# A change to a kernel

A Trainium2 kernel in Tile for eight cores. Each change is traced through the code before it is run; then its result is given, and at the end why.

## The inputs

From the reference program:

~~~python
D_MODEL = 2048
BATCH = 1
SEQ = 256
DEPTH = 1
MEM_LEN = 256
D_FF = 256 * math.ceil(8 * D_MODEL / 3 / 256)
BRANCH_WIDTH = D_MODEL // 2
N_BRANCH = 3
CONV_WIDTH = BRANCH_WIDTH
CONV_K = 3
NSA_HEAD_DIM = 64
NSA_HEADS = BRANCH_WIDTH // NSA_HEAD_DIM
NSA_GROUPS = 4
NSA_HPG = NSA_HEADS // NSA_GROUPS
NSA_KV = NSA_GROUPS * NSA_HEAD_DIM
CMP_LEN = 32
CMP_STRIDE = 16
CMP_HIDDEN = 4 * NSA_HEAD_DIM
SLC_LEN = 64
SLC_TOP = 16
WIN = 512
Q_BLOCK = 128
MEM_HEADS = 4
MEM_HEAD_DIM = BRANCH_WIDTH // MEM_HEADS
EPS = 1e-6
NEG_INF = -1e30
FORCE_SCORE = 1e9
IN_SPLITS = (CONV_WIDTH, CONV_WIDTH, CONV_WIDTH,
             NSA_HEADS * NSA_HEAD_DIM,
             6 * NSA_KV,
             3 * NSA_HEADS,
             MEM_HEADS * MEM_HEAD_DIM,
             N_BRANCH * D_MODEL)
D_IN = sum(IN_SPLITS)
kernel_name = 'hybrid_conv_nsa_mem_macaron'
~~~

The reference program's inputs, by name, type and shape, before any split over the cores:

~~~text
x: bfloat16 [1, 256, 2048]
mem: bfloat16 [1, 256, 2048]
ffn1_norm: bfloat16 [1, 2048]
ffn1_w_gate: bfloat16 [1, 2048, 5632]
ffn1_w_up: bfloat16 [1, 2048, 5632]
ffn1_w_down: bfloat16 [1, 5632, 2048]
mix_norm: bfloat16 [1, 2048]
mem_norm: bfloat16 [1, 2048]
w_in: bfloat16 [1, 2048, 12848]
conv_w: bfloat16 [1, 3, 1024]
nsa_q_norm: bfloat16 [1, 64]
nsa_kc_norm: bfloat16 [1, 64]
nsa_ks_norm: bfloat16 [1, 64]
nsa_kw_norm: bfloat16 [1, 64]
cmp_pe_k: bfloat16 [1, 32, 64]
cmp_w1_k: bfloat16 [1, 2048, 256]
cmp_w2_k: bfloat16 [1, 256, 64]
cmp_pe_v: bfloat16 [1, 32, 64]
cmp_w1_v: bfloat16 [1, 2048, 256]
cmp_w2_v: bfloat16 [1, 256, 64]
w_mem_kv: bfloat16 [1, 2048, 2048]
mem_q_norm: bfloat16 [1, 256]
mem_k_norm: bfloat16 [1, 256]
w_branch: bfloat16 [1, 3, 1024, 2048]
w_o: bfloat16 [1, 2048, 2048]
ffn2_norm: bfloat16 [1, 2048]
ffn2_w_gate: bfloat16 [1, 2048, 5632]
ffn2_w_up: bfloat16 [1, 2048, 5632]
ffn2_w_down: bfloat16 [1, 5632, 2048]
~~~

## The kernel

This version passes the check below. Parts that the changes do not touch are left out, as marked.

~~~python
import concourse.bass as bass
from concourse import mybir
BF = mybir.dt.bfloat16
F16 = mybir.dt.float16
F32 = mybir.dt.float32
A = mybir.AluOpType
AF = mybir.ActivationFunctionType
AX = mybir.AxisListType
GROUPS = [list(range(8))]
ALL = ("core_a", "core_b", "hbm")
EPS = 1e-6
NEG = -1e30
DEPTH = 3
HS = 1.0 / 16.0
KORD = list(range(0, 16, 2)) + list(range(1, 16, 2))
def input_shard_spec():
    c2 = (None, None, ALL)
    return {
        "ffn1_w_gate": c2,
        "ffn1_w_up": c2,
        "ffn1_w_down": (None, ALL, None),
        "ffn2_w_gate": c2,
# ... lines 23 to 33 left out
def kernel(tc, ins, outs):
    nc = tc.nc
    pe, ve, se, gp, sy = nc.tensor, nc.vector, nc.scalar, nc.gpsimd, nc.sync
    out = outs[0]
    from contextlib import ExitStack
    with ExitStack() as st:
        p1 = st.enter_context(tc.sbuf_pool(name="p1", bufs=1))
        p2 = st.enter_context(tc.sbuf_pool(name="p2", bufs=2))
# ... lines 42 to 45 left out
        def S(shape, dt, tag, pool=p1):
            return pool.tile(shape, dt, name=tag, tag=tag)
        def ACC(shape, dt=F32):
            return pa.tile(shape, dt, name="acc", tag="acc")
        def TP(shape, dt=F32):
            return pt.tile(shape, dt, name="tp", tag="tp")
        class Carve:
            def __init__(self, t, off=0):
                self.t, self.off = t, off
# ... lines 55 to 70 left out
        def wait_on(i, on):
            tc.add_manual_dep(i.ins, on.ins.name, mybir.DependencyInfo(mybir.DependencyClass.Sync, mybir.DependencyReason.DATA),
                              reason="stream order")
        def issue(dst, src, depth=DEPTH, after=None):
            i = sy.dma_start(out=dst, in_=src)
            if after is not None:
                wait_on(i, after)
            if len(loads) >= depth:
                wait_on(i, loads[-depth])
            loads.append(i)
        pending = []
        def load(dst, src, depth=DEPTH):
            pending.append((dst, src, depth))
        def flow(n, after=None):
            for j in range(min(n, len(pending))):
                dst, src, depth = pending.pop(0)
                issue(dst, src, depth, after if j == 0 else None)
        xt = S([128, 2, 2048], BF, "xt")
        for a in range(2):
            for c in range(2):
                sy.dma_start(out=xt[:, a, c * 1024:(c + 1) * 1024], in_=ins["x"][0, a * 128:(a + 1) * 128, c * 1024:(c + 1) * 1024])
        vec = S([48, 128], BF, "vec")
        ve.memset(vec[:], 0.0)
        se.activation(S([48, 1], F32, "ld")[:], vec[:, 0:1], AF.Square)
        vec1 = S([16, 128], BF, "vec1")
        sy.dma_start(out=vec1[:], in_=ins["ffn1_norm"][0, :].rearrange("(k p) -> k p", p=128))
        V_MEM, V_MIX, V_F2, V_CONV, V_Q, V_KC, V_KS, V_KW, V_MQ, V_MK = 16, 32, 34, 36, 39, 40, 41, 42, 43, 45
        pid = nc.partition_id()
        grp = pid // 2
        hf = pid % 2
        def load_gu(tile_, gate, up, n0):
            for parts, n in ((((gate, 0, 352, 0), (up, 0, 352, 768)), n0), (((gate, 352, 704, 352),), 8), (((up, 352, 640, 1120),), 8),
                             (((up, 640, 704, 704),), 16)):
                for k in range(0, 16, n):
                    for w, c0, c1, o in parts:
                        load(tile_[:, k:k + n, o:o + c1 - c0],
                             w[0, k * 128:(k + n) * 128, c0:c1].rearrange("(k p) f -> p k f", p=128), 4 if n < 8 else DEPTH)
        wgu = S([128, 16, 1408], BF, "B")
        load_gu(wgu, ins["ffn1_w_gate"], ins["ffn1_w_up"], 4)
        flow(99)
        wd = S([128, 6, 2048], BF, "C")
        for j in range(5):
            load(wd[:, j, :], ins["ffn1_w_down"][0, j * 128:(j + 1) * 128, :])
        load(wd[0:64, 5, :], ins["ffn1_w_down"][0, 640:704, :])
        mt_ = S([128, 2, 2048], BF, "mt")
        for a in range(2):
            load(mt_[:, a, :], ins["mem"][0, a * 128:(a + 1) * 128, :])
        ew = S([128, 16 * 1408], BF, "E")
        wqkv = ew[:, 0:16 * 326].rearrange("p (k f) -> p k f", k=16)
        wbcu = ew[:, 16 * 326:16 * 710].rearrange("p (k f) -> p k f", k=16)
        wqm = ew[:, 16 * 710:16 * 966].rearrange("p (k f) -> p k f", k=16)
        wkm = ew[:, 16 * 966:16 * 1222].rearrange("p (k f) -> p k f", k=16)
        w1 = ew[0:64, 16 * 1222:16 * 1222 + 2048].rearrange("p (i l c) -> p i l c", i=2, l=32)
        win = ins["w_in"][0, :, :].rearrange("(k p) f -> p k f", p=128)
        wkv_src = ins["w_mem_kv"][0, :, :].rearrange("(k p) f -> p k f", p=128)
        for k in range(0, 16, 8):
            load(wkm[:, k:k + 8, :], wkv_src[:, k:k + 8, :])
        for k in range(0, 16, 8):
            load(wqkv[:, k:k + 8, 0:320], win[:, k:k + 8, bass.ds(3072 + pid * 320, 320)])
        load(wqkv[:, :, 320:326], win[:, :, bass.ds(5632 + pid * 6, 6)])
        for k in range(0, 16, 8):
            load(wqm[:, k:k + 8, :], win[:, k:k + 8, bass.ds(5680 + grp * 256, 256)])
        for i in (1, 2, 0):
            for k in range(0, 16, 8):
                load(wbcu[:, k:k + 8, i * 128:(i + 1) * 128], win[:, k:k + 8, bass.ds(i * 1024 + pid * 128, 128)])
        flow(12)
        wz = S([128, 512], BF, "sg", p2)
        ve.memset(wz[:], 0.0)
        def warm(n):
            ps = TP([128, 512])
            for _ in range(n):
                pe.matmul(ps[:], wz[:, 0:128], wz[:], start=True, stop=True)
        warm(11)
        id32 = S([128, 128], F32, "id32")
        gp.memset(id32[:], 0.0)
        gp.affine_select(out=id32[:], in_=id32[:], compare_op=A.not_equal, fill=1.0, base=0,
                         pattern=[[-1, 128]], channel_multiplier=1)
        mhalf = S([128, 8], F32, "mhalf")
        gp.memset(mhalf[:], -0.5)
        phalf = S([128, 8], F32, "phalf")
        gp.memset(phalf[:], 0.5)
        idb = S([128, 128], BF, "idb")
        id16 = S([128, 128], F16, "id16")
        ve.tensor_copy(idb[:], id32[:])
        ve.tensor_copy(id16[:], id32[:])
        id8 = S([128, 128], BF, "id8")
        ve.tensor_scalar_mul(id8[:], id32[:], 2.0 * HS)
        id2 = S([128, 128], BF, "id2")
        ve.tensor_scalar_mul(id2[:], id32[:], 2.0)
        ones32 = S([128, 128], F32, "ones32")
        ve.memset(ones32[:], 1.0)
        ones16 = S([128, 128], F16, "ones16")
        ve.memset(ones16[:], 1.0)
        onesb = S([128, 1], BF, "onesb")
        ve.memset(onesb[:], 1.0)
        def rpow(dst, src, n, half=mhalf):
            gp.tensor_tensor(dst, src, half[0:src.shape[0], 0:n], op=A.pow)
        def ms_of(ss, n, dim, tag):
            m = S([ss.shape[0], n], F32, tag)
            ve.tensor_scalar(m[:], ss, 1.0 / dim, EPS, op0=A.mult, op1=A.add)
            return m
        def sumsq(src, jk, eng, acc):
            if eng is se:
                se.activation(jk, src, AF.Square, accum_out=acc)
            else:
                ve.scalar_tensor_tensor(jk, src, 1.0, src, op0=A.mult, op1=A.mult, accum_out=acc)
        def prep_a(src, dst, tag):
            ss = S([128, 2, 3], F32, tag + "ss")
            ve.memset(ss[:], 0.0)
            jk = dst[:, :, :].rearrange("p k t -> p (k t)")
            for a, c0, c1, eng, i in ((0, 0, 1024, se, 0), (0, 1024, 2048, ve, 1), (1, 0, 1024, se, 0), (1, 1024, 1536, ve, 1), (1, 1536, 2048, se, 2)):
                sumsq(src[:, a, c0:c1], jk[:, a * 2048 + c0:a * 2048 + c1], eng, ss[:, a, i:i + 1])
            s2 = S([128, 2], F32, tag + "s2")
            ve.tensor_reduce(s2[:], ss[:], axis=AX.X, op=A.add)
            m = ms_of(s2[:], 2, 2048, tag + "ms")
            r = S([128, 2], F32, tag + "r")
            rpow(r[:], m[:], 2)
            return m, r
        def prep_d(r, tag):
            dg = S([128, 2, 128], F16, tag + "dg")
            for a in range(2):
                ve.tensor_scalar_mul(dg[:, a, :], id32[:], r[:, a:a + 1])
            return dg
        def prep_b(src, g, dst, dg, ks):
            for k in ks:
                ps = TP([128, 256])
                for a in range(2):
                    pe.matmul(ps[:, a * 128:(a + 1) * 128], src[:, a, k * 128:(k + 1) * 128], dg[:, a, :], start=True, stop=True)
                if k % 2 == 0:
                    ve.tensor_scalar_mul(dst[:, k, :], ps[:], g[:, k:k + 1])
                else:
                    se.activation(dst[:, k, :], ps[:], AF.Copy, scale=g[:, k:k + 1])
        h1 = S([128, 16, 256], F16, "hT")
        msx, rx = prep_a(xt, h1, "x")
        rmsx = S([128, 2], F32, "rmsx")
        rpow(rmsx[:], msx[:], 2, phalf)
        dgx = prep_d(rx, "x")
        pv = TP([128, 16], BF)
        pe.transpose(pv[:], vec1[:], idb[0:16, 0:16])
        vt1 = S([128, 16], F32, "vt1")
        ve.tensor_copy(vt1[:], pv[:])
        gp.memset(wd[64:128, 5, :], 0.0)
        def vrow(r, n, src):
            gp.dma_start(out=vec[r:r + n, :], in_=src)
        vrow(16, 16, ins["mem_norm"][0, :].rearrange("(k p) -> k p", p=128))
        vrow(32, 2, ins["mix_norm"][0, :].rearrange("(k p) -> k p", p=128))
        vrow(34, 2, ins["ffn2_norm"][0, :].rearrange("(k p) -> k p", p=128))
        vrow(36, 3, ins["conv_w"][0, :, :])
        for i, nm in enumerate(("nsa_q_norm", "nsa_kc_norm", "nsa_ks_norm", "nsa_kw_norm")):
            for d in range(2):
                gp.dma_start(out=vec[39 + i:40 + i, d * 64:(d + 1) * 64], in_=ins[nm][0:1, :])
        vrow(43, 2, ins["mem_q_norm"][0, :].rearrange("(k p) -> k p", p=128))
        vrow(45, 2, ins["mem_k_norm"][0, :].rearrange("(k p) -> k p", p=128))
        w2 = S([32, 2, 8, 64], BF, "w2")
        pes = S([32, 2, 64], BF, "pes")
        for i, sfx in enumerate(("k", "v")):
            gp.dma_start(out=pes[:, i, :], in_=ins["cmp_pe_" + sfx][0, :, :])
            gp.dma_start(out=w1[:, i, :, :], in_=ins["cmp_w1_" + sfx][0, :, :].rearrange("(l d) c -> d l c", d=64))
            gp.dma_start(out=w2[:, i, :, :], in_=ins["cmp_w2_" + sfx][0, :, :].rearrange("(r c) d -> c r d", c=32))
        msk = S([128, 128], BF, "msk")
        gp.memset(msk[:], 0.0)
        gp.affine_select(out=msk[:], in_=msk[:], compare_op=A.is_ge, fill=NEG, base=0,
                         pattern=[[-1, 128]], channel_multiplier=1)
        cmk = S([128, 2, 2, 16], BF, "cmk")
# ... lines 235 to 240 left out
        gp.memset(av[:], 1.0)
        gp.affine_select(out=av[:], in_=av[:], compare_op=A.is_ge, fill=0.0, base=-31,
                         pattern=[[128, 2]], channel_multiplier=1)
        def bcast_diag(cols):
            ds = []
            for a in range(2):
                d = S([128, 128], F32, "bdg", p2)
                ve.tensor_scalar_mul(d[:], id32[:], cols[:, a:a + 1])
                ds.append(d)
            return ds
        def bcast_row(ds, o):
            ps = TP([128, 256])
            for a in range(2):
                pe.matmul(ps[:, a * 128:(a + 1) * 128], ones32[:], ds[a][:], start=True, stop=True)
            se.copy(o[:], ps[:, 0:256])
        def bcast(cols, o):
            bcast_row(bcast_diag(cols), o)
        def mmk(ps, lf, rf, ks, first, last):
            for k in ks:
                i = pe.matmul(ps, lf(k), rf(k), start=(first and k == ks[0]), stop=(last and k == ks[-1]))
            return i
        allk = list(range(16))
        a2 = S([128, 5120], F16, "hidA")
        a2b = S([128, 5632], F16, "hidB")
        a2s = [a2[:, i * 2048:(i + 1) * 2048].rearrange("p (r t) -> p r t", r=8) for i in range(2)]
        a2d = [a2b[:, i * 2048:(i + 1) * 2048].rearrange("p (r t) -> p r t", r=8) for i in range(2)]
        hid1 = a2b[:, 4096:4096 + 1536].rearrange("p (j t) -> p j t", j=6)
        x1A = S([128, 8, 2, 256], F16, "x1A")
        stA = S([128, 8, 2], F32, "stA")
# ... lines 270 to 272 left out
        def token_rstd(stt, tag):
            tot = S([128, 2], F32, tag + "t")
            ve.tensor_reduce(tot[:], stt.rearrange("p r a -> p a r"), axis=AX.X, op=A.add)
            m = ms_of(tot[:], 2, 2048, tag + "m")
            r = S([128, 2], F32, tag)
            rpow(r[:], m[:], 2)
            return r
        with tc.collective(replica_groups=GROUPS, shared_outs=[a2d[0], a2d[1], x1A[:], stA[:], kvmA[:]], sems=6) as cc:
            pg, pu = {}, {}
            def hidden1(f):
                t = S([128, 256], F32, "sg", p2)
                se.activation(t[:], pg[f][:], AF.Tanh, scale=0.5)
                v = S([128, 256], F32, "sv", p2)
                ve.scalar_tensor_tensor(v[:], t[:], 1.0, pg[f][:], op0=A.add, op1=A.mult)
                ve.scalar_tensor_tensor(hid1[:, f, :], pu[f][:], 0.5 * HS, v[:], op0=A.mult, op1=A.mult)
            def gu1(dct, gi, f):
                dct[f] = ACC([128, 256])
                mmk(dct[f][:], lambda k: wgu[:, k, gi * 768 + f * 128:gi * 768 + (f + 1) * 128], lambda k: h1[:, k, :], allk, True, True)
            for f in (0, 1):
                pg[f], pu[f] = ACC([128, 256]), ACC([128, 256])
            def first_tiles(k):
                for gi, dct in ((0, pg), (1, pu)):
                    for f in (0, 1):
                        pe.matmul(dct[f][:], wgu[:, k, gi * 768 + f * 128:gi * 768 + (f + 1) * 128], h1[:, k, :], start=k == 0, stop=k == 15)
            prep_b(xt, vt1, h1, dgx, (0, 1, 2))
            for k in range(16):
                first_tiles(k)
                if k + 3 < 16:
                    prep_b(xt, vt1, h1, dgx, (k + 3,))
            ve.memset(hid1[64:128, 5, :], 0.0)
            s16 = S([128, 2], F16, "s16")
            s32 = S([128, 2], F32, "s32")
            sinv = S([128, 2], F32, "sinv")
            ve.tensor_scalar(sinv[:], rmsx[:], 1.0, None, op0=A.add)
            ve.reciprocal(s32[:], sinv[:])
            ve.tensor_copy(s16[:], s32[:])
            ve.reciprocal(sinv[:], s16[:])
            sf = S([128, 2], F32, "sf")
            ve.tensor_copy(sf[:], s16[:])
            for f in (0, 1):
                hidden1(f)
            gu1(pg, 0, 2)
            gu1(pg, 0, 3)
            sps = TP([128, 256])
            for a in range(2):
                d = S([128, 128], F16, "bdg", p2)
                ve.tensor_scalar_mul(d[:], id16[:], sf[:, a:a + 1])
                pe.matmul(sps[:, a * 128:(a + 1) * 128], ones16[:], d[:], start=True, stop=True)
            se.copy(sb[:], sps[:])
            pvv = TP([128, 48], BF)
            pe.transpose(pvv[:], vec[:], idb[0:48, 0:48])
            vt = S([128, 48], F32, "vt")
# ... lines 325 to 328 left out
            hidden1(2)
            gu1(pu, 1, 3)
            hidden1(3)
            ps = ACC([128, 256])
            mmk(ps[:], lambda k: wgu[:, k, 640:768], lambda k: h1[:, k, :], allk, True, True)
            t = S([128, 256], F32, "sg", p2)
            se.activation(t[0:64, :], ps[0:64, :], AF.Tanh, scale=0.5)
            v = S([128, 256], F32, "sv", p2)
            ve.scalar_tensor_tensor(v[0:64, :], t[0:64, :], 1.0, ps[0:64, :], op0=A.add, op1=A.mult)
            ve.scalar_tensor_tensor(hid1[0:64, 5, :], ps[64:128, :], 0.5 * HS, v[0:64, :], op0=A.mult, op1=A.mult)
            gu1(pg, 0, 4)
            gu1(pu, 1, 4)
            hidden1(4)
            bw = S([128, 16 * 1408], BF, "B")
# ... lines 343 to 354 left out
            JORD = (0, 1, 2, 3, 5, 4)
            def down1(par, rs_, together=1):
                for r0 in range(rs_[0], rs_[-1] + 1, together):
                    pss = [ACC([128, 256]) for _ in range(together)]
                    for js in (JORD[0:5], JORD[5:6]):
                        for i, ps in enumerate(pss):
                            d = 2 * (r0 + i) + par
                            for j in js:
                                last = pe.matmul(ps[:], wd[:, j, d * 128:(d + 1) * 128], hid1[:, j, :], start=j == 0, stop=j == 4)
                    for i, ps in enumerate(pss):
                        if (r0 + i) % 2 == 0:
                            se.copy(a2s[par][:, r0 + i, :], ps[:])
                        else:
                            ve.tensor_copy(a2s[par][:, r0 + i, :], ps[:])
                return last
            def send1(par):
                inc = cc.remote_dma_broadcast_einops(a2d[par], a2s[par], remote_sem=cc.sems[par], rearrange="R p S f -> S p R f")
                cc.wait_inc(cc.sems[par], inc, acquire=[a2d[par]])
            def sum1(dt):
# ... lines 374 to 383 left out
                se.activation(sq[:, dt, :], ps[:], AF.Square, scale=0.5 / HS)
                se.activation(x1T[:, dt, :], ps[:], AF.Copy, scale=0.5 / HS)
                return last
            down1(0, range(0, 4), 2)
            memT = S([128, 16, 256], F16, "hT")
            _, rm = prep_a(mt_, memT, "m")
            last = down1(0, range(4, 8))
            send1(0)
            for r in range(8):
# ... lines 393 to 401 left out
            def kvm(m):
                pk = ACC([128, 256])
                last = mmk(pk[:], lambda k: memT[:, k, m * 128:(m + 1) * 128], lambda k: wkm[:, k, :], allk, True, True)
                se.activation(km[:, m, :], pk[:], AF.Copy)
                return last
# ... lines 407 to 422 left out
            r1 = token_rstd(stA[:], "r1")
            rs = S([128, 2], F32, "rs")
            ve.tensor_tensor(rs[:], r1[:], sinv[:], op=A.mult)
            rsh = S([128, 1], F32, "rsh")
            ve.tensor_copy(rsh[:], rs[:, bass.ds(hf, 1)])
        b2 = S([128, 5120], F16, "hidA")
        b2b = S([128, 5120], F16, "hidB")
        kvh = [b2[:, a * 2560:(a + 1) * 2560] for a in range(2)]
        ycA = b2b[:, 0:2048].bitcast(BF).rearrange("p (r t) -> p r t", r=8)
        ymA = b2b[:, 2048:4096].rearrange("p (r d t) -> p r d t", r=8, d=2)
        ynA = S([128, 8, 256], F16, "ynA")[:]
        hcA = S([32, 8, 2, 60], F16, "hcA")
        cs = Carve(S([128, 12288], F16, "C"))
        ct = cs([64, 2, 5, 256], F16)
        cl = Carve(cs.t)
        x2T, x2b, xo2 = cl([128, 2, 2, 128], F32), cl([128, 2, 2, 128], BF), cl([128, 2, 2, 128], BF)
        c_xt = Carve(S([128, 4096], F16, "xt"))
        c_b2 = Carve(b2b, 4096)
        with tc.collective(replica_groups=GROUPS, shared_outs=[kvh[0], kvh[1], ycA, ymA, hcA[:]], sems=6) as cc:
            hk = lambda k: x1A[:, k // 2, k % 2, :]
            pq = [ACC([128, 326]) for _ in range(2)]
            def qkv(ks, first):
                for a in range(2):
                    last = mmk(pq[a][:], lambda k: hk(k)[:, a * 128:(a + 1) * 128], lambda k: wqkv[:, k, :], ks, first, not first)
                return last
            pc = [None] * 3
            def bcu(i):
                pc[i] = ACC([128, 256])
                mmk(pc[i][:], lambda k: wbcu[:, k, i * 128:(i + 1) * 128], hk, KORD, True, True)
            def send(dst, src, i, pat):
                inc = cc.remote_dma_broadcast_einops(dst, src, remote_sem=cc.sems[i], repeat=pat)
                cc.wait_inc(cc.sems[i], inc, acquire=[dst])
            c_me = Carve(S([128, 4096], F16, "hT"))
            ve.memset(ct[:, :, 4, :], 0.0)
            for i in range(2):
                pp = TP([64, 32], BF)
                pe.transpose(pp[:], pes[:, i, :], idb[0:32, 0:32])
                ve.tensor_copy(ct[:, i, 4, 0:32], pp[:])
            qT = cs([128, 2, 256], F16)
            ve.memset(qT[:], 0.0)
            cu = c_xt([128, 258], F32)
# ... lines 464 to 473 left out
            ve.scalar_tensor_tensor(gmm[:], vt[:, V_MQ:V_MQ + 2], 1.0 / 16.0, vt[:, V_MK:V_MK + 2], op0=A.mult, op1=A.mult)
            qkv(KORD[0:8], True)
            rbd = bcast_diag(rs)
            qkv(KORD[8:16], False)
            kvs = cs([128, 2, 320], F16)
            glg = S([128, 2, 6], F32, "glg")
            for a in range(2):
                ve.tensor_scalar_mul(kvs[:, a, :], pq[a][:, 0:320], rs[:, a:a + 1])
                send(kvh[a].rearrange("p (r f) -> p r f", r=8), kvs[:, a, :], a, "R p f -> S p R f")
            for a in range(2):
                ve.tensor_scalar_mul(glg[:, a, :], pq[a][:, 320:326], rs[:, a:a + 1])
            pm = ACC([128, 256])
            last = mmk(pm[:], lambda k: x1A[:, k // 2, k % 2, bass.ds(hf * 128, 128)], lambda k: wqm[:, k, :], allk, True, True)
            flow(6, last)
            kmr = S([128, 2], F32, "kmr")
            kmo = c_b2([128, 2, 256], F16)
# ... lines 490 to 508 left out
            for m in range(2):
                ve.tensor_scalar_mul(kmo[:, m, :], kmo[:, m, :], kmp[:, m:m + 1])
            qmn = cs([128, 256], F16)
            ve.tensor_scalar_mul(qmn[:], qmf[:], qmr[:, 0:1])
            rb = cs([128, 256], F32)
            bcast_row(rbd, rb)
            gt = S([128, 2, 2, 3], F32, "gt")
            gtf = gt[:].rearrange("p a h b -> p (a h b)")
            se.activation(gtf, glg[:].rearrange("p a f -> p (a f)"), AF.Tanh, scale=0.5)
            kk = cs([128, 2, 2, 64], F16)
            vv = cs([128, 2, 2, 64], F16)
            kv4 = [kvh[a][:, 1024:2560].rearrange("p (t g d) -> p t g d", t=6, g=4) for a in range(2)]
            for a in range(2):
                ve.tensor_copy(kk[:, a, :, :].unsqueeze(2), kv4[a][:, 2:6:2, bass.ds(grp, 1), :])
# ... lines 523 to 534 left out
            qss = S([128, 4], F32, "qss")
            ve.tensor_reduce(qss[:], ks_[:], axis=AX.X, op=A.add)
            qm_ = ms_of(qss[:], 4, 64, "qms")
            qr = S([128, 4], F32, "qr")
            rpow(qr[:], qm_[:], 4)
            for i in range(2):
                pct = TP([64, 4, 256], F16)
                for g in range(4):
                    for a in range(2):
                        pe.transpose(pct[:, g, a * 128:(a + 1) * 128], kvh[a][:, 1024 + i * 256 + g * 64:1024 + i * 256 + (g + 1) * 64], id16[:])
                se.copy(ct[:, i, 0:3, :], pct[:, 0:3, :])
                ve.tensor_copy(ct[:, i, 3:4, :], pct[:, 3:4, :])
            kmT = cs([128, 2, 256], F16)
            qmT = cs([128, 2, 128], F16)
            pkm = TP([128, 2, 2, 128], F16)
            for d in range(2):
                for m in range(2):
# ... lines 552 to 560 left out
            ve.tensor_tensor(qn[:].rearrange("p a h d -> p (a h) d"), qf[:].rearrange("p a (h d) -> p (a h) d", d=64),
                             qr[:].unsqueeze(2).to_broadcast([128, 4, 64]), op=A.mult)
            kn = cs([128, 4, 2, 64], F16)
            for d in range(2):
                ve.tensor_tensor(kn[:, :, d, :], kkf, kr[:].unsqueeze(2).to_broadcast([128, 4, 64]), op=A.mult)
            hcs = S([32, 2, 60], F16, "hcs")
            for i in range(2):
                ph = TP([32, 5, 15])
                for l in range(32):
                    pe.matmul(ph[:], w1[:, i, l, :], ct[:, i, :, l:l + 225:16], start=l == 0, stop=l == 31)
                phf = ph[:, 0:4, :].rearrange("p g n -> p (g n)")
                cbh = S([32, 1], F32, "cbh", p2)
                ve.tensor_scalar_mul(cbh[:], ph[:, 4, 0:1], 0.5)
                th = S([32, 60], F32, "th", p2)
                se.activation(th[:], phf, AF.Tanh, scale=0.5, bias=cbh[:, 0:1])
                ah = S([32, 60], F32, "ah", p2)
                ve.tensor_scalar(ah[:], phf, 0.5, cbh[:, 0:1], op0=A.mult, op1=A.add)
                ve.scalar_tensor_tensor(hcs[:, i, :], th[:], 1.0, ah[:], op0=A.add, op1=A.mult)
            send(hcA[:], hcs[:], 3, "R p a f -> S p R a f")
            psm = TP([128, 256])
            for d in range(2):
                pe.matmul(psm[:], qmT[:, d, :], kmT[:, d, :], start=d == 0, stop=d == 1)
# ... lines 583 to 613 left out
            P = {}
            def scores(a):
                n = 128 * (a + 1)
                for h in range(2):
                    ps = ACC([128, 2, 256])
                    for ty in range(2):
                        pe.matmul(ps[:, ty, 0:n], qT[:, h, a * 128:(a + 1) * 128], kT[:, ty, 0:n], start=True, stop=False, skip_group_check=True)
                        pe.matmul(ps[:, ty, a * 128:n], idb[:], msk[:], start=False, stop=True, skip_group_check=True)
                    mx = S([128, 2], F32, "mx", p2)
                    ve.tensor_reduce(mx[:], ps[:, :, 0:n], axis=AX.X, op=A.max, negate=True)
                    P[a, h] = c_me([128, 2, n], F16)
                    for ty in range(2):
                        se.activation(P[a, h][:, ty, :], ps[:, ty, 0:n], AF.Exp, bias=mx[:, ty:ty + 1], accum_out=rsum[:, a, h, ty + 1:ty + 2])
            tg = cs([128, 3, 2, 256], F16)
            mgz = {}
            def merge_gate(n, c):
                ps = ACC([128, 256])
                last = mmk(ps[:], lambda k: wmg[:, k, n, c * 128:(c + 1) * 128], hk, allk, True, True)
                mgz[n, c] = ps
                return last
            def merge_act(n, c):
                zg = S([128, 256], F32, "sa", p2)
                ve.tensor_tensor(zg[:], mgz[n, c][:], rb[:], op=A.mult)
                se.activation(tg[:, n, c, :], zg[:], AF.Tanh, scale=0.5)
            def probs(a):
                fac = S([128, 2, 2], F32, "fac", p2)
                ve.reciprocal(fac[:], rsum[:, a, :, 1:3])
                ve.tensor_tensor(fac[:], fac[:], gt[:, a, :, 1:3], op=A.mult)
                for h in range(2):
                    for ty in range(2):
                        ve.tensor_scalar_mul(P[a, h][:, ty, :], P[a, h][:, ty, :], fac[:, h, ty:ty + 1])
            def probs_t(a):
                nk = a + 1
                pp = TP([128, 4 * nk, 128], F16)
                for h in range(2):
                    for ty in range(2):
                        for b in range(nk):
                            pe.transpose(pp[:, (h * 2 + ty) * nk + b, :], P[a, h][:, ty, b * 128:(b + 1) * 128], id16[:])
                if a == 0:
                    se.copy(pT[a][:], pp[:])
                else:
                    se.copy(pT[a][:, 0:4, :], pp[:, 0:4, :])
                    ve.tensor_copy(pT[a][:, 4:8, :], pp[:, 4:8, :])
# ... lines 657 to 674 left out
            merge_gate(0, 0)
            PcT = c_me([128, 4, 128], F16)
            pk2 = TP([15, 2, 64])
            for i in range(2):
                for r in range(8):
                    pe.matmul(pk2[:, i, :], hcA[:, r, i, bass.ds(grp * 15, 15)], w2[:, i, r, :], start=r == 0, stop=r == 7)
            kcs = S([15, 64], F32, "kcs")
            kcss = S([15, 1], F32, "kcss")
            se.activation(kcs[:], pk2[:, 0, :], AF.Square, accum_out=kcss[:])
            kcm = ms_of(kcss[:], 1, 64, "kcm")
            kcr = S([15, 1], F32, "kcr")
# ... lines 686 to 833 left out
        with tc.collective(replica_groups=GROUPS, shared_outs=[h[:] for h in hid2] + [outA[:]], sems=9) as cc:
            bcast_row(r2d, rf)
            ve.tensor_scalar_mul(rfh[:], rf[:], 0.5)
            def hidden2(f, g_ap, u_ap, n):
                a_ = S([128, 256], F32, "sa", p2)
                ve.tensor_tensor(a_[0:n, :], g_ap, rf[0:n, :], op=A.mult)
# ... lines 840 to 849 left out
            def gu2(f):
                pg[f], pu[f] = ACC([128, 256]), ACC([128, 256])
                for gi, dct in ((0, pg), (1, pu)):
                    mmk(dct[f][:], lambda k: wgu2[:, k, gi * 768 + f * 128:gi * 768 + (f + 1) * 128], h2, allk, True, True)
# ... lines 854 to 881 left out
~~~

## The check

Each version is built for the chip and then run in the instruction-level simulator with its race detector on. The run must end, and the outputs must be finite and agree with the reference within bounds. A version can fail by a data race, a semaphore race, a deadlock, NaN or inf, wrong values, a read of memory that it has not written, or a refusal by the build. The simulator fills memory that was never written with NaN and refuses most reads of bytes that still belong to an earlier tile. Tile gives a tile its slot at its first write; tiles of one tag take their slots in the order in which the code first writes them, while other ready work may be reordered; a deadlock over slots is found when the kernel is built. The race detector takes semaphore waits and drains, with what follows from them, as order. Queue order serves between TensorE's matmuls and transposes, except in the row-tile case below; on another engine it does not order a compute instruction's write after an earlier compute instruction's read, whatever the distance. It also counts as data races, when nothing orders them, two engines on one PSUM bank and 32-partition quadrant, reads included; two matmuls from different row tiles of one tiling mode into one bank and quadrant; and two Pool instructions in which different Q7 cores both read or both write the same 16 partitions, the cores being counted from each operand's start partition. A wait on an engine's compute instruction covers its earlier compute instructions. Most reads of SBUF or PSUM bytes last written under another tensor's name are refused, padding included.

## Change 1, to the kernel above

~~~diff
--- before.py
+++ after.py
@@ -85,19 +85,17 @@
             for j in range(min(n, len(pending))):
                 dst, src, depth = pending.pop(0)
                 issue(dst, src, depth, after if j == 0 else None)
-        xt = S([128, 2, 2048], BF, "xt")
-        for a in range(2):
-            for c in range(2):
-                sy.dma_start(out=xt[:, a, c * 1024:(c + 1) * 1024], in_=ins["x"][0, a * 128:(a + 1) * 128, c * 1024:(c + 1) * 1024])
+        vec1 = S([16, 128], BF, "vec1")
+        se.dma_start(out=vec1[:], in_=ins["ffn1_norm"][0, :].rearrange("(k p) -> k p", p=128))
         vec = S([48, 128], BF, "vec")
         ve.memset(vec[:], 0.0)
         se.activation(S([48, 1], F32, "ld")[:], vec[:, 0:1], AF.Square)
-        vec1 = S([16, 128], BF, "vec1")
-        sy.dma_start(out=vec1[:], in_=ins["ffn1_norm"][0, :].rearrange("(k p) -> k p", p=128))
+        xt = S([128, 2, 2048], BF, "xt")
+        wgu = S([128, 16, 1408], BF, "B")
+        def load_x(c):
+            for a in range(2):
+                sy.dma_start(out=xt[:, a, c * 1024:(c + 1) * 1024], in_=ins["x"][0, a * 128:(a + 1) * 128, c * 1024:(c + 1) * 1024])
         V_MEM, V_MIX, V_F2, V_CONV, V_Q, V_KC, V_KS, V_KW, V_MQ, V_MK = 16, 32, 34, 36, 39, 40, 41, 42, 43, 45
-        pid = nc.partition_id()
-        grp = pid // 2
-        hf = pid % 2
         def load_gu(tile_, gate, up, n0):
             for parts, n in ((((gate, 0, 352, 0), (up, 0, 352, 768)), n0), (((gate, 352, 704, 352),), 8), (((up, 352, 640, 1120),), 8),
                              (((up, 640, 704, 704),), 16)):
@@ -105,8 +103,14 @@
                     for w, c0, c1, o in parts:
                         load(tile_[:, k:k + n, o:o + c1 - c0],
                              w[0, k * 128:(k + n) * 128, c0:c1].rearrange("(k p) f -> p k f", p=128), 4 if n < 8 else DEPTH)
-        wgu = S([128, 16, 1408], BF, "B")
         load_gu(wgu, ins["ffn1_w_gate"], ins["ffn1_w_up"], 4)
+        load_x(0)
+        flow(2)
+        load_x(1)
+        flow(2)
+        pid = nc.partition_id()
+        grp = pid // 2
+        hf = pid % 2
         flow(99)
         wd = S([128, 6, 2048], BF, "C")
         for j in range(5):
@@ -120,14 +124,18 @@
         wbcu = ew[:, 16 * 326:16 * 710].rearrange("p (k f) -> p k f", k=16)
         wqm = ew[:, 16 * 710:16 * 966].rearrange("p (k f) -> p k f", k=16)
         wkm = ew[:, 16 * 966:16 * 1222].rearrange("p (k f) -> p k f", k=16)
-        w1 = ew[0:64, 16 * 1222:16 * 1222 + 2048].rearrange("p (i l c) -> p i l c", i=2, l=32)
+        w1 = ew[:, 16 * 1222:16 * 1222 + 2048].rearrange("p (l h i c) -> p l h i c", l=16, h=2, i=2)
+        gp.memset(ew[:, 16 * 1222:16 * 1222 + 2048], 0.0)
         win = ins["w_in"][0, :, :].rearrange("(k p) f -> p k f", p=128)
         wkv_src = ins["w_mem_kv"][0, :, :].rearrange("(k p) f -> p k f", p=128)
         for k in range(0, 16, 8):
             load(wkm[:, k:k + 8, :], wkv_src[:, k:k + 8, :])
         for k in range(0, 16, 8):
-            load(wqkv[:, k:k + 8, 0:320], win[:, k:k + 8, bass.ds(3072 + pid * 320, 320)])
-        load(wqkv[:, :, 320:326], win[:, :, bass.ds(5632 + pid * 6, 6)])
+            load(wqkv[:, k:k + 8, :], win[:, k:k + 8, bass.ds(3072 + pid * 326, 326)])
+        for i, sfx in enumerate(("k", "v")):
+            for h in range(2):
+                load(w1[64 * i:64 * i + 64, :, h, i, :],
+                     ins["cmp_w1_" + sfx][0, h * 1024:(h + 1) * 1024, :].rearrange("(l d) c -> d l c", d=64))
         for k in range(0, 16, 8):
             load(wqm[:, k:k + 8, :], win[:, k:k + 8, bass.ds(5680 + grp * 256, 256)])
         for i in (1, 2, 0):
@@ -140,7 +148,7 @@
             ps = TP([128, 512])
             for _ in range(n):
                 pe.matmul(ps[:], wz[:, 0:128], wz[:], start=True, stop=True)
-        warm(11)
+        warm(2)
         id32 = S([128, 128], F32, "id32")
         gp.memset(id32[:], 0.0)
         gp.affine_select(out=id32[:], in_=id32[:], compare_op=A.not_equal, fill=1.0, base=0,
@@ -157,12 +165,12 @@
         ve.tensor_scalar_mul(id8[:], id32[:], 2.0 * HS)
         id2 = S([128, 128], BF, "id2")
         ve.tensor_scalar_mul(id2[:], id32[:], 2.0)
-        ones32 = S([128, 128], F32, "ones32")
-        ve.memset(ones32[:], 1.0)
         ones16 = S([128, 128], F16, "ones16")
         ve.memset(ones16[:], 1.0)
         onesb = S([128, 1], BF, "onesb")
         ve.memset(onesb[:], 1.0)
+        onesB = S([128, 128], BF, "onesB")
+        ve.memset(onesB[:], 1.0)
         def rpow(dst, src, n, half=mhalf):
             gp.tensor_tensor(dst, src, half[0:src.shape[0], 0:n], op=A.pow)
         def ms_of(ss, n, dim, tag):
@@ -174,10 +182,9 @@
                 se.activation(jk, src, AF.Square, accum_out=acc)
             else:
                 ve.scalar_tensor_tensor(jk, src, 1.0, src, op0=A.mult, op1=A.mult, accum_out=acc)
-        def prep_a(src, dst, tag):
+        def prep_a(src, jk, tag):
             ss = S([128, 2, 3], F32, tag + "ss")
             ve.memset(ss[:], 0.0)
-            jk = dst[:, :, :].rearrange("p k t -> p (k t)")
             for a, c0, c1, eng, i in ((0, 0, 1024, se, 0), (0, 1024, 2048, ve, 1), (1, 0, 1024, se, 0), (1, 1024, 1536, ve, 1), (1, 1536, 2048, se, 2)):
                 sumsq(src[:, a, c0:c1], jk[:, a * 2048 + c0:a * 2048 + c1], eng, ss[:, a, i:i + 1])
             s2 = S([128, 2], F32, tag + "s2")
@@ -200,15 +207,26 @@
                     ve.tensor_scalar_mul(dst[:, k, :], ps[:], g[:, k:k + 1])
                 else:
                     se.activation(dst[:, k, :], ps[:], AF.Copy, scale=g[:, k:k + 1])
-        h1 = S([128, 16, 256], F16, "hT")
-        msx, rx = prep_a(xt, h1, "x")
-        rmsx = S([128, 2], F32, "rmsx")
-        rpow(rmsx[:], msx[:], 2, phalf)
-        dgx = prep_d(rx, "x")
+        a2 = S([128, 5216], F16, "hidA")
+        a2b = S([128, 5632], F16, "hidB")
+        h1 = S([128, 16, 256], BF, "hT")
         pv = TP([128, 16], BF)
         pe.transpose(pv[:], vec1[:], idb[0:16, 0:16])
         vt1 = S([128, 16], F32, "vt1")
         ve.tensor_copy(vt1[:], pv[:])
+        def prep_x(ks):
+            for k in ks:
+                ps = TP([128, 256], BF)
+                for a in range(2):
+                    pe.transpose(ps[:, a * 128:(a + 1) * 128], xt[:, a, k * 128:(k + 1) * 128], idb[:])
+                if k % 2 == 0:
+                    ve.tensor_scalar_mul(h1[:, k, :], ps[:], vt1[:, k:k + 1])
+                else:
+                    se.activation(h1[:, k, :], ps[:], AF.Copy, scale=vt1[:, k:k + 1])
+        prep_x(range(8))
+        msx, rx = prep_a(xt, a2[:, 0:4096], "x")
+        rmsx = S([128, 2], F32, "rmsx")
+        rpow(rmsx[:], msx[:], 2, phalf)
         gp.memset(wd[64:128, 5, :], 0.0)
         def vrow(r, n, src):
             gp.dma_start(out=vec[r:r + n, :], in_=src)
@@ -221,12 +239,12 @@
                 gp.dma_start(out=vec[39 + i:40 + i, d * 64:(d + 1) * 64], in_=ins[nm][0:1, :])
         vrow(43, 2, ins["mem_q_norm"][0, :].rearrange("(k p) -> k p", p=128))
         vrow(45, 2, ins["mem_k_norm"][0, :].rearrange("(k p) -> k p", p=128))
-        w2 = S([32, 2, 8, 64], BF, "w2")
+        w2 = S([64, 8, 128], BF, "w2")
+        gp.memset(w2[:], 0.0)
         pes = S([32, 2, 64], BF, "pes")
         for i, sfx in enumerate(("k", "v")):
             gp.dma_start(out=pes[:, i, :], in_=ins["cmp_pe_" + sfx][0, :, :])
-            gp.dma_start(out=w1[:, i, :, :], in_=ins["cmp_w1_" + sfx][0, :, :].rearrange("(l d) c -> d l c", d=64))
-            gp.dma_start(out=w2[:, i, :, :], in_=ins["cmp_w2_" + sfx][0, :, :].rearrange("(r c) d -> c r d", c=32))
+            gp.dma_start(out=w2[32 * i:32 * i + 32, :, 64 * i:64 * i + 64], in_=ins["cmp_w2_" + sfx][0, :, :].rearrange("(r c) d -> c r d", c=32))
         msk = S([128, 128], BF, "msk")
         gp.memset(msk[:], 0.0)
         gp.affine_select(out=msk[:], in_=msk[:], compare_op=A.is_ge, fill=NEG, base=0,
@@ -244,14 +262,16 @@
         def bcast_diag(cols):
             ds = []
             for a in range(2):
-                d = S([128, 128], F32, "bdg", p2)
-                ve.tensor_scalar_mul(d[:], id32[:], cols[:, a:a + 1])
+                d = S([128, 2, 128], BF, "bdg", p2)
+                ve.tensor_scalar_mul(d[:, 0, :], id32[:], cols[:, a:a + 1])
+                ve.scalar_tensor_tensor(d[:, 1, :], id32[:], cols[:, a:a + 1], d[:, 0, :], op0=A.mult, op1=A.subtract)
                 ds.append(d)
             return ds
         def bcast_row(ds, o):
             ps = TP([128, 256])
             for a in range(2):
-                pe.matmul(ps[:, a * 128:(a + 1) * 128], ones32[:], ds[a][:], start=True, stop=True)
+                for i in range(2):
+                    pe.matmul(ps[:, a * 128:(a + 1) * 128], onesB[:], ds[a][:, i, :], start=i == 0, stop=i == 1, skip_group_check=True)
             se.copy(o[:], ps[:, 0:256])
         def bcast(cols, o):
             bcast_row(bcast_diag(cols), o)
@@ -260,8 +280,6 @@
                 i = pe.matmul(ps, lf(k), rf(k), start=(first and k == ks[0]), stop=(last and k == ks[-1]))
             return i
         allk = list(range(16))
-        a2 = S([128, 5120], F16, "hidA")
-        a2b = S([128, 5632], F16, "hidB")
         a2s = [a2[:, i * 2048:(i + 1) * 2048].rearrange("p (r t) -> p r t", r=8) for i in range(2)]
         a2d = [a2b[:, i * 2048:(i + 1) * 2048].rearrange("p (r t) -> p r t", r=8) for i in range(2)]
         hid1 = a2b[:, 4096:4096 + 1536].rearrange("p (j t) -> p j t", j=6)
@@ -279,26 +297,34 @@
             return r
         with tc.collective(replica_groups=GROUPS, shared_outs=[a2d[0], a2d[1], x1A[:], stA[:], kvmA[:]], sems=6) as cc:
             pg, pu = {}, {}
+            rfx = S([128, 2, 256], F32, "ynA")
+            def act1(o, g_ap, u_ap, n):
+                a_ = S([128, 256], F32, "sa", p2)
+                ve.tensor_tensor(a_[0:n, :], g_ap, rfx[0:n, 0, :], op=A.mult)
+                t = S([128, 256], F32, "sg", p2)
+                se.activation(t[0:n, :], a_[0:n, :], AF.Tanh, scale=0.5)
+                v = S([128, 256], F32, "sv", p2)
+                ve.tensor_tensor(a_[0:n, :], a_[0:n, :], rfx[0:n, 1, :], op=A.mult)
+                ve.scalar_tensor_tensor(v[0:n, :], t[0:n, :], 1.0, a_[0:n, :], op0=A.add, op1=A.mult)
+                ve.tensor_tensor(o, u_ap, v[0:n, :], op=A.mult)
             def hidden1(f):
-                t = S([128, 256], F32, "sg", p2)
-                se.activation(t[:], pg[f][:], AF.Tanh, scale=0.5)
-                v = S([128, 256], F32, "sv", p2)
-                ve.scalar_tensor_tensor(v[:], t[:], 1.0, pg[f][:], op0=A.add, op1=A.mult)
-                ve.scalar_tensor_tensor(hid1[:, f, :], pu[f][:], 0.5 * HS, v[:], op0=A.mult, op1=A.mult)
+                act1(hid1[:, f, :], pg[f][:], pu[f][:], 128)
             def gu1(dct, gi, f):
                 dct[f] = ACC([128, 256])
                 mmk(dct[f][:], lambda k: wgu[:, k, gi * 768 + f * 128:gi * 768 + (f + 1) * 128], lambda k: h1[:, k, :], allk, True, True)
             for f in (0, 1):
                 pg[f], pu[f] = ACC([128, 256]), ACC([128, 256])
-            def first_tiles(k):
+            for k0 in range(0, 16, 4):
                 for gi, dct in ((0, pg), (1, pu)):
-                    for f in (0, 1):
-                        pe.matmul(dct[f][:], wgu[:, k, gi * 768 + f * 128:gi * 768 + (f + 1) * 128], h1[:, k, :], start=k == 0, stop=k == 15)
-            prep_b(xt, vt1, h1, dgx, (0, 1, 2))
-            for k in range(16):
-                first_tiles(k)
-                if k + 3 < 16:
-                    prep_b(xt, vt1, h1, dgx, (k + 3,))
+                    for k in range(k0, k0 + 4):
+                        for f in (0, 1):
+                            pe.matmul(dct[f][:], wgu[:, k, gi * 768 + f * 128:gi * 768 + (f + 1) * 128], h1[:, k, :], start=k == 0, stop=k == 15)
+                if k0 < 8:
+                    prep_x(range(k0 + 8, k0 + 12))
+                if k0 == 4:
+                    dgx = bcast_diag(rx)
+            bcast_row(dgx, rfx[:, 0, :])
+            ve.tensor_scalar_mul(rfx[:, 1, :], rfx[:, 0, :], 0.5 * HS)
             ve.memset(hid1[64:128, 5, :], 0.0)
             s16 = S([128, 2], F16, "s16")
             s32 = S([128, 2], F32, "s32")
@@ -311,11 +337,14 @@
             ve.tensor_copy(sf[:], s16[:])
             for f in (0, 1):
                 hidden1(f)
-            gu1(pg, 0, 2)
-            gu1(pg, 0, 3)
+            for f in (2, 3):
+                pg[f] = ACC([128, 256])
+            for ks in (allk[0:8], allk[8:16]):
+                for f in (2, 3):
+                    mmk(pg[f][:], lambda k: wgu[:, k, f * 128:(f + 1) * 128], lambda k: h1[:, k, :], ks, ks[0] == 0, ks[0] == 8)
             sps = TP([128, 256])
             for a in range(2):
-                d = S([128, 128], F16, "bdg", p2)
+                d = S([128, 128], F16, "bdf", p2)
                 ve.tensor_scalar_mul(d[:], id16[:], sf[:, a:a + 1])
                 pe.matmul(sps[:, a * 128:(a + 1) * 128], ones16[:], d[:], start=True, stop=True)
             se.copy(sb[:], sps[:])
@@ -331,11 +360,7 @@
             hidden1(3)
             ps = ACC([128, 256])
             mmk(ps[:], lambda k: wgu[:, k, 640:768], lambda k: h1[:, k, :], allk, True, True)
-            t = S([128, 256], F32, "sg", p2)
-            se.activation(t[0:64, :], ps[0:64, :], AF.Tanh, scale=0.5)
-            v = S([128, 256], F32, "sv", p2)
-            ve.scalar_tensor_tensor(v[0:64, :], t[0:64, :], 1.0, ps[0:64, :], op0=A.add, op1=A.mult)
-            ve.scalar_tensor_tensor(hid1[0:64, 5, :], ps[64:128, :], 0.5 * HS, v[0:64, :], op0=A.mult, op1=A.mult)
+            act1(hid1[0:64, 5, :], ps[0:64, :], ps[64:128, :], 64)
             gu1(pg, 0, 4)
             gu1(pu, 1, 4)
             hidden1(4)
@@ -386,7 +411,7 @@
                 return last
             down1(0, range(0, 4), 2)
             memT = S([128, 16, 256], F16, "hT")
-            _, rm = prep_a(mt_, memT, "m")
+            _, rm = prep_a(mt_, memT[:, :, :].rearrange("p k t -> p (k t)"), "m")
             last = down1(0, range(4, 8))
             send1(0)
             for r in range(8):
@@ -425,15 +450,15 @@
             ve.tensor_tensor(rs[:], r1[:], sinv[:], op=A.mult)
             rsh = S([128, 1], F32, "rsh")
             ve.tensor_copy(rsh[:], rs[:, bass.ds(hf, 1)])
-        b2 = S([128, 5120], F16, "hidA")
+        b2 = S([128, 5216], F16, "hidA")
         b2b = S([128, 5120], F16, "hidB")
-        kvh = [b2[:, a * 2560:(a + 1) * 2560] for a in range(2)]
+        kvh = [b2[:, a * 2608:(a + 1) * 2608] for a in range(2)]
         ycA = b2b[:, 0:2048].bitcast(BF).rearrange("p (r t) -> p r t", r=8)
         ymA = b2b[:, 2048:4096].rearrange("p (r d t) -> p r d t", r=8, d=2)
         ynA = S([128, 8, 256], F16, "ynA")[:]
-        hcA = S([32, 8, 2, 60], F16, "hcA")
+        hcA = S([64, 8, 60], F16, "hcA")
         cs = Carve(S([128, 12288], F16, "C"))
-        ct = cs([64, 2, 5, 256], F16)
+        ct = cs([128, 5, 256], F16)
         cl = Carve(cs.t)
         x2T, x2b, xo2 = cl([128, 2, 2, 128], F32), cl([128, 2, 2, 128], BF), cl([128, 2, 2, 128], BF)
         c_xt = Carve(S([128, 4096], F16, "xt"))
@@ -453,11 +478,10 @@
                 inc = cc.remote_dma_broadcast_einops(dst, src, remote_sem=cc.sems[i], repeat=pat)
                 cc.wait_inc(cc.sems[i], inc, acquire=[dst])
             c_me = Carve(S([128, 4096], F16, "hT"))
-            ve.memset(ct[:, :, 4, :], 0.0)
-            for i in range(2):
-                pp = TP([64, 32], BF)
-                pe.transpose(pp[:], pes[:, i, :], idb[0:32, 0:32])
-                ve.tensor_copy(ct[:, i, 4, 0:32], pp[:])
+            ve.memset(ct[:, 4, :], 0.0)
+            pp = TP([128, 32], BF)
+            pe.transpose(pp[:], pes[:], idb[0:32, 0:32])
+            ve.tensor_copy(ct[:, 4, 0:32], pp[:])
             qT = cs([128, 2, 256], F16)
             ve.memset(qT[:], 0.0)
             cu = c_xt([128, 258], F32)
@@ -475,13 +499,11 @@
             qkv(KORD[0:8], True)
             rbd = bcast_diag(rs)
             qkv(KORD[8:16], False)
-            kvs = cs([128, 2, 320], F16)
+            kvs = cs([128, 2, 326], F16)
             glg = S([128, 2, 6], F32, "glg")
             for a in range(2):
-                ve.tensor_scalar_mul(kvs[:, a, :], pq[a][:, 0:320], rs[:, a:a + 1])
+                ve.tensor_scalar_mul(kvs[:, a, :], pq[a][:], rs[:, a:a + 1])
                 send(kvh[a].rearrange("p (r f) -> p r f", r=8), kvs[:, a, :], a, "R p f -> S p R f")
-            for a in range(2):
-                ve.tensor_scalar_mul(glg[:, a, :], pq[a][:, 320:326], rs[:, a:a + 1])
             pm = ACC([128, 256])
             last = mmk(pm[:], lambda k: x1A[:, k // 2, k % 2, bass.ds(hf * 128, 128)], lambda k: wqm[:, k, :], allk, True, True)
             flow(6, last)
@@ -512,9 +534,6 @@
             ve.tensor_scalar_mul(qmn[:], qmf[:], qmr[:, 0:1])
             rb = cs([128, 256], F32)
             bcast_row(rbd, rb)
-            gt = S([128, 2, 2, 3], F32, "gt")
-            gtf = gt[:].rearrange("p a h b -> p (a h b)")
-            se.activation(gtf, glg[:].rearrange("p a f -> p (a f)"), AF.Tanh, scale=0.5)
             kk = cs([128, 2, 2, 64], F16)
             vv = cs([128, 2, 2, 64], F16)
             kv4 = [kvh[a][:, 1024:2560].rearrange("p (t g d) -> p t g d", t=6, g=4) for a in range(2)]
@@ -537,13 +556,21 @@
             qm_ = ms_of(qss[:], 4, 64, "qms")
             qr = S([128, 4], F32, "qr")
             rpow(qr[:], qm_[:], 4)
-            for i in range(2):
-                pct = TP([64, 4, 256], F16)
-                for g in range(4):
+            for g in range(0, 4, 2):
+                pct = TP([128, 2, 256], F16)
+                for i in range(2):
                     for a in range(2):
-                        pe.transpose(pct[:, g, a * 128:(a + 1) * 128], kvh[a][:, 1024 + i * 256 + g * 64:1024 + i * 256 + (g + 1) * 64], id16[:])
-                se.copy(ct[:, i, 0:3, :], pct[:, 0:3, :])
-                ve.tensor_copy(ct[:, i, 3:4, :], pct[:, 3:4, :])
+                        pe.transpose(pct[:, i, a * 128:(a + 1) * 128],
+                                     kvh[a][:, 1024:1536].rearrange("p (i g d) -> p i g d", i=2, g=4)[:, :, g + i, :], id16[:])
+                if g == 0:
+                    se.copy(ct[:, 0:2, :], pct[:])
+                else:
+                    ve.tensor_copy(ct[:, 2:4, :], pct[:])
+            gt = S([128, 2, 2, 3], F32, "gt")
+            gtf = gt[:].rearrange("p a h b -> p (a h b)")
+            for a in range(2):
+                ve.tensor_copy(glg[:, a, :], kvh[a][:, bass.ds(2560 + pid * 6, 6)])
+            se.activation(gtf, glg[:].rearrange("p a f -> p (a f)"), AF.Tanh, scale=0.5)
             kmT = cs([128, 2, 256], F16)
             qmT = cs([128, 2, 128], F16)
             pkm = TP([128, 2, 2, 128], F16)
@@ -563,20 +590,22 @@
             kn = cs([128, 4, 2, 64], F16)
             for d in range(2):
                 ve.tensor_tensor(kn[:, :, d, :], kkf, kr[:].unsqueeze(2).to_broadcast([128, 4, 64]), op=A.mult)
-            hcs = S([32, 2, 60], F16, "hcs")
-            for i in range(2):
-                ph = TP([32, 5, 15])
-                for l in range(32):
-                    pe.matmul(ph[:], w1[:, i, l, :], ct[:, i, :, l:l + 225:16], start=l == 0, stop=l == 31)
-                phf = ph[:, 0:4, :].rearrange("p g n -> p (g n)")
-                cbh = S([32, 1], F32, "cbh", p2)
-                ve.tensor_scalar_mul(cbh[:], ph[:, 4, 0:1], 0.5)
-                th = S([32, 60], F32, "th", p2)
-                se.activation(th[:], phf, AF.Tanh, scale=0.5, bias=cbh[:, 0:1])
-                ah = S([32, 60], F32, "ah", p2)
-                ve.tensor_scalar(ah[:], phf, 0.5, cbh[:, 0:1], op0=A.mult, op1=A.add)
-                ve.scalar_tensor_tensor(hcs[:, i, :], th[:], 1.0, ah[:], op0=A.add, op1=A.mult)
-            send(hcA[:], hcs[:], 3, "R p a f -> S p R a f")
+            hcs = S([64, 60], F16, "hcs")
+            ph = TP([128, 5, 16])
+            for l in range(16):
+                pe.matmul(ph[:], w1[:, l, :, :, :], ct[:, :, l:l + 241:16], start=l == 0, stop=l == 15)
+            hsum = S([64, 5, 15], F32, "hsum")
+            ve.tensor_copy(hsum[:], ph[64:128, :, 1:16])
+            ve.tensor_tensor(hsum[:], ph[0:64, :, 0:15], hsum[:], op=A.add)
+            phf = hsum[:, 0:4, :].rearrange("p g n -> p (g n)")
+            cbh = S([64, 1], F32, "cbh")
+            ve.tensor_scalar_mul(cbh[:], hsum[:, 4, 0:1], 0.5)
+            th = S([64, 60], F32, "th")
+            se.activation(th[:], phf, AF.Tanh, scale=0.5, bias=cbh[:, 0:1])
+            ah = S([64, 60], F32, "ah")
+            ve.tensor_scalar(ah[:], phf, 0.5, cbh[:, 0:1], op0=A.mult, op1=A.add)
+            ve.scalar_tensor_tensor(hcs[:], th[:], 1.0, ah[:], op0=A.add, op1=A.mult)
+            send(hcA[:], hcs[:], 3, "R p f -> S p R f")
             psm = TP([128, 256])
             for d in range(2):
                 pe.matmul(psm[:], qmT[:, d, :], kmT[:, d, :], start=d == 0, stop=d == 1)
@@ -675,9 +704,8 @@
             merge_gate(0, 0)
             PcT = c_me([128, 4, 128], F16)
             pk2 = TP([15, 2, 64])
-            for i in range(2):
-                for r in range(8):
-                    pe.matmul(pk2[:, i, :], hcA[:, r, i, bass.ds(grp * 15, 15)], w2[:, i, r, :], start=r == 0, stop=r == 7)
+            for r in range(8):
+                pe.matmul(pk2[:], hcA[:, r, bass.ds(grp * 15, 15)], w2[:, r, :], start=r == 0, stop=r == 7)
             kcs = S([15, 64], F32, "kcs")
             kcss = S([15, 1], F32, "kcss")
             se.activation(kcs[:], pk2[:, 0, :], AF.Square, accum_out=kcss[:])
~~~

### Trace

1. Hunks in order.
 - Loads: `vec1` comes on the ACT queue, `x` in two column halves interleaved with gate/up loads, `pid` later.
 - `w1` becomes [128, l16, h2, i2, c32] in `ew` with a Pool memset and four loads; `wqkv` is one 326-column slice.
 - `warm(2)`; `ones32` out, `onesB` in.
 - `prep_a` takes scratch; `a2` (5216) and `a2b` move up; `h1` is BF and filled by `prep_x`.
 - `w2` is block-diagonal [64,8,128]; `bcast_diag`/`bcast_row` use BF pairs.
 - First collective: `rfx` (tag ynA), `act1` (tag sa), reordered first tiles, interleaved pg2/pg3, tag bdf.
 - Second: `kvh` 2608 wide, `ct` [128,5,256], `kvs` 326, gates from `kvh`, `pct`, `ph`, `hsum`, `hcs`, `hcA` [64,8,60], `pk2`.

2. Loads. Are all bytes of `xt` issued before a read? `load_x(0)` gives columns 0..1023, `load_x(1)` 1024..2047, both before `prep_x` and `prep_a`. `load_gu` uses no `pid`, so the later `pid` definition is harmless. `vec1` is written before its transpose. Closed.

3. Column regrouping. `3072 + pid * 326` covers 3072..5680 over eight cores, exactly 1024 + 1536 + 48 columns. The gather lays core r at r*326, so `kvh[a]` holds those 2608 columns in source order: q 0..1023, kv 1024..2559, gates 2560..2607. `2560 + pid * 6` therefore matches the old `5632 + pid * 6`. The `rs` scaling is now applied inside `kvs`, for the same tokens. 2*2608 = 5216 fits `b2`. `glg` is read after the send's wait acquires `kvh[a]`. Values agree, with F16 rounding of the logits.

4. Pending-list counts. Before: 6 wd + 2 mem + 2 wkm + 2 wqkv + 1 + 2 wqm + 6 wbcu = 21; `flow(12)` left 9. After: 6+2+2+2+4+2+6 = 24; `flow(12)` again ends exactly after wqkv and leaves 12. Could a later bounded `flow` leave a wbcu load unissued when `bcu` reads it? The flows between here and `flow(6, last)` stand in left-out lines, as do the `bcu` calls; this stays open as a risk. `wqm` and `w1` are ahead of wbcu in the list.

5. `w1`. 16*2*2*32 = 2048 elements, inside `ew` (19552 + 2048 = 21600 ≤ 22528). The load for (i,h) fills partitions 64i..64i+63 at column h*64+i*32+c; the other blocks keep the memset zero. The memset precedes the loads in code and overlaps them, so Tile orders them. No NaN enters through unwritten blocks.

6. Compression arithmetic. At l=15 the slice is 15..255, 16 elements, inside 256. Row h*64+i*32+c of `ph` at m holds half h at tokens 16m+l. Window n needs half 0 at m=n and half 1 at m=n+1: `ph[0:64, :, 0:15]` plus `ph[64:128, :, 1:16]`. First n=0 uses m=0,1; last n=14 uses m=14,15. Group 4 carries the position encoding in columns 0..31, so n=0 gives the bias as before. VectorE takes one PSUM input per instruction here; the shift from partition 64 to 0 also occurs in the old `ps[64:128, :]` line, and the two-SBUF-input quadrant hazard does not arise.

7. New transposes. `pes[:]` [32,(2,64)] gives `pp` [128,32] with partition i*64+d. For `pct`, `[:, :, g + i, :]` keeps the k/v axis and selects group g+i, giving partition kv*64+d; `ct[:, 0:2]` and `ct[:, 2:4]` receive groups 0,1 and 2,3. Dtypes match the identity in each. Are multi-dimensional stationary operands legal? Every later dimension is a free-axis step under the Trainium skill's SBUF page, so `[2,64]` with a stride of 256 is a legal pattern. Whether the builder demands equal dimension counts (also `pk2[:]` [15,2,64] against `w2[:, r, :]` [64,128]) is not printed; element counts agree: 128 each. A small refusal risk remains.

8. `w2`/`pk2`. Partition 32i+c, column 64i+d, remaining blocks zero by memset; `hcs` rows are i*32+c. Sum over r gives k in `pk2[:, 0, :]` and v in `[:, 1, :]`, one accumulation group instead of two. Correct. The added Pool memset on 0..63 follows the wd memset on 64..127: the starting cores 0-3 touch disjoint partitions. The DMAs into `w2` wait for its memset, so they bring an extra Pool wait before `msk`.

9. Normalisation moved past the matmul. `h1` = x*g untouched by r. `act1`: a = gate*r, t = tanh(a/2), a*(r*0.5*HS)*(t+1)*up equals silu(r*gate)*(r*up)*HS, the old value. `rfx` is written by `bcast_row(dgx, rfx[:, 0, :])` and the scalar multiply before `hidden1`. For n=64, `u_ap` is PSUM at 64 and `v` SBUF at 0: one PSUM input, legal.

10. `bcast_row` groups. For a=0: start, then add; for a=1 the start clears bits over the bank, but the a=0 columns are complete and data survive. The PSUM page of the Trainium skill says `first_mm` clears bits, not data. d1 is the residual id*r − d0, so precision stays near 16 bits. `bdg` has two slots; `dgx` is consumed by `bcast_row` before `rbd` is written, and the F16 diagonals now use `bdf`.

11. First tiles and PSUM slots. k0=0 and 4 read h1 0..7, produced by `prep_x(range(8))`; `prep_x(8..11)` is emitted after k0=0 and `prep_x(12..15)` after k0=4, before k0=8 and 12 read them. Four ACC tiles as before. pg2/pg3 open only after `hidden1(0)`, `hidden1(1)` are written; those depend on `bcast_row`, emitted earlier on TensorE. pg2, pg3 run k 0..7 with start at 0, then 8..15 with stop at 15. No slot cycle.

12. Tag reuse. `rfx` takes the ynA slot (2048 of 4096 bytes) and is done with in the first collective; `ynA` is written later. `a2` is scratch for `prep_a` at 0..4095 and later `a2s`, under one name. Both are ordered by Tile.

13. `cl = Carve(cs.t)` aliases C from offset 0: 1024+512+512 = 2048 F16 elements. Old `ct` covered 2560, so x2T/x2b/xo2 lay inside it. New `ct` ends at 1280 and `qT` occupies 1280..1791; what follows may start at 1792. Is `qT` still read after x2b is written? `qT` is read in `scores`, while x2T is by name the state after the branches, which needs the attention result. Same tile, so Tile orders the overlap; only a read after the overwrite in code order would give wrong values. The x2T writes are in left-out lines.

14. Space: ones32 −512, onesB +256, hidA +192, bdf +512, hcA −960, xdg −512, `hsum` +300, `cbh`/`th`/`ah` about halved. No growth.

15. Weighing: every printed value derivation agrees with the old one and every new operand has a writer. The riskiest new access is the strided `pct` transpose with the halved `ct`; `[:, :, g + i, :]` together with `ct[:, 0:2, :]` closes its layout. Remaining doubts are the flow count, the aliasing with `qT`, and shape checks of the builder, none shown to fail. Forecast: passes.

Verdict before the run: it passes the check (chance of passing: 75 in 100).

### Result

The version was refused by the build.

~~~text
AssertionError: matmul: the stationary operand (lhsT) lowers to [[5216, 128], [256, 2], [1, 64]], which must be a [K, M] pattern with exactly one free dimension (got 3 dims including the partition dim); slice or rearrange lhsT so its free dims merge (the compiler back end: "RHS AP can only have one free dimension")
~~~

## Trying a fix

The message says that a stationary operand keeps two free dimensions, `[256, 2]` and `[1, 64]`, on a 5216-element row. That row is `b2`, so the line is the new `pct` transpose: `[:, :, g + i, :]` takes 64 key columns and, 256 columns further on, 64 value columns. Since 256 is not 64, they do not merge, and TensorE's stationary operand must have one free dimension. Step 7 wrongly called this pattern legal. `pes[:]` and `w1[:, l, :, :, :]` are also multi-dimensional, but their strides are contiguous and merge to 128. A repair can lay each group's keys and values side by side before the transpose. One VectorE copy per token half does so and keeps the eight 128-column transposes; reordering the gather would disturb `kv4` and the single `win` slice.

~~~diff
--- before.py
+++ after.py
@@ -460,4 +460,5 @@
         cs = Carve(S([128, 12288], F16, "C"))
         ct = cs([128, 5, 256], F16)
+        ctok = cs([128, 2, 512], F16)
         cl = Carve(cs.t)
         x2T, x2b, xo2 = cl([128, 2, 2, 128], F32), cl([128, 2, 2, 128], BF), cl([128, 2, 2, 128], BF)
@@ -557,10 +558,12 @@
             qr = S([128, 4], F32, "qr")
             rpow(qr[:], qm_[:], 4)
+            for a in range(2):
+                ve.tensor_copy(ctok[:, a, :].rearrange("p (g i d) -> p g i d", g=4, i=2),
+                               kvh[a][:, 1024:1536].rearrange("p (i g d) -> p g i d", i=2, g=4))
             for g in range(0, 4, 2):
                 pct = TP([128, 2, 256], F16)
                 for i in range(2):
                     for a in range(2):
-                        pe.transpose(pct[:, i, a * 128:(a + 1) * 128],
-                                     kvh[a][:, 1024:1536].rearrange("p (i g d) -> p i g d", i=2, g=4)[:, :, g + i, :], id16[:])
+                        pe.transpose(pct[:, i, a * 128:(a + 1) * 128], ctok[:, a, (g + i) * 128:(g + i + 1) * 128], id16[:])
                 if g == 0:
                     se.copy(ct[:, 0:2, :], pct[:])
~~~

Each stationary operand becomes 128 adjacent columns, keys then values of group g+i, so `ct` gets the intended rows. `ctok` adds 1024 elements: `ct`, `ctok` and `kvs` take 2956 against 3200 before the change. `ct` with `ctok` again covers the 2048 elements of `x2T`, `x2b` and `xo2`, so `qT` lies outside. The main risks are faults the refusal hid: the shape of `pk2[:]` against `w2[:, r, :]`, and the bounded flow count. Chance of passing: 66 in 100.

The patched version passed the check.

The run confirms that the copied, adjacent columns are accepted and that values stay in bounds; the patched version was not run on a chip. The patch cures the fault. It gives up reading `kvh` directly: two VectorE copies and 1024 elements of `ctok` now stand before the transposes. That `ctok` keeps `qT` beyond element 2048 rests on how `Carve` packs, in left-out lines. No run shows that the placement was needed.

## Why change 1 failed

The rule comes from the message: after merging, a stationary operand has exactly one free dimension, and in a transpose the data is that operand. Two dimensions like these merge only where the outer step equals the inner count times the inner step. Before the change each of these transposes took 64 adjacent columns of one group, for keys and values separately, so nothing had to merge.

On a chip. The build refuses this version, so no program exists and nothing reaches a chip.

The trace in hindsight. Step 7 went wrong. It asked "Are multi-dimensional stationary operands legal?" and answered that a "stride of 256 is a legal pattern", resting on the SBUF page. That page gives an operand's general form, one start address with step and count pairs; the build holds a matmul's stationary operand to a narrower one, as its message shows. The remaining doubt was then put on equal dimension counts, which is another question: the patched version passes with `pk2[:]` and `w2[:, r, :]` unchanged.

The printed code offered the contrast: the old transposes took `kvh[a][:, 1024 + i * 256 + g * 64:1024 + i * 256 + (g + 1) * 64]`, a single run, and the other printed stationary operands of the version before the change are single runs too. That was a reason to work out whether the new slice merges.

Step 4 is also off in one word. It says that `flow(12)` "again ends exactly after wqkv", but in the old code the twelve loads end after the two 320-column loads, and `load(wqkv[:, :, 320:326], ...)` is among the 9 left. Its counts hold, and this has no part in the refusal.

To carry over. When a rewrite makes a matmul's or transpose's stationary operand a strided multi-dimensional slice, work out whether its free dimensions merge into one (outer step equal to inner count times inner step); the build here refuses it otherwise.
